# A change to a kernel

A Trainium2 kernel in raw Bass. Each change is traced through the code before it is run; then its result is given, and at the end why.

## The inputs

From the reference program:

~~~python
D_MODEL = 1024
BATCH = 1
SEQ = 512
DEPTH = 1
N_MIXERS = 2
POOL_EXPAND = 2
D_POOL = POOL_EXPAND * D_MODEL
POOL_WINDOWS = (2, 4, 8, 16)
N_POOL_GROUPS = len(POOL_WINDOWS)
POOL_GROUP = D_POOL // N_POOL_GROUPS
HEAD_DIM = 64
N_HEADS = D_MODEL // HEAD_DIM
N_KV = 4
HPG = N_HEADS // N_KV
D_ATT = N_HEADS * HEAD_DIM
D_KV = N_KV * HEAD_DIM
N_BRANCH = 3
CMP_BLOCK = 32
CMP_STRIDE = 16
CMP_HIDDEN = 4 * HEAD_DIM
SEL_BLOCK = 64
SEL_TOPN = 8
WINDOW = 256
Q_BLOCK = 64
NSA_SPLITS = (D_ATT, D_KV, D_KV, D_KV, D_KV, D_KV, D_KV, D_ATT, N_BRANCH * N_HEADS)
NSA_VALUE_SLOTS = (2, 4, 6)
D_NSA_IN = sum(NSA_SPLITS)
N_POOL_LAYERS = (DEPTH + N_MIXERS - 1) // N_MIXERS
N_NSA_LAYERS = DEPTH // N_MIXERS
DN_ALPHA = (2.0 * DEPTH) ** 0.25
DN_BETA = (8.0 * DEPTH) ** -0.25
LN_EPS = 1e-5
NEG_INF = -1e30
FORCE_SCORE = 1e9
CHUNK = 64
MIX_WIDTH = D_MODEL
CONV_W = MIX_WIDTH // 2
LRU_W = MIX_WIDTH - CONV_W
N_CONV_HEADS = 8
N_LRU_HEADS = 8
CONV_HD = CONV_W // N_CONV_HEADS
def setup_inputs(seed=0):
    out = dict(first_inputs(seed))
    for name, value in second_inputs(seed + 1).items():
        if name != "x":
            out[name + "_2"] = value
    return out
def setup_inputs(seed=0):
    import zlib
    import numpy as np
    out = dict(_drawn_inputs(seed))
    spreads = {}
    factors = {'pool_scale': 8.0,
     'norm1_g_2': 5.534,
     'conv_b_b_2': 3.409,
     'b_r_2': 21.672,
     'b_i_2': 8.0,
     'gn_a_2': 52.439,
     'gn_b_2': 59.463,
     'norm2_g_2': 25.721,
     'final_g_2': 25.55}
    for name, (base, spread) in spreads.items():
        noise = np.random.default_rng([zlib.crc32(name.encode()), seed]).standard_normal(out[name].shape)
        drawn = base * np.exp(spread * noise) if base else spread * noise
        out[name] = __import__('jax').numpy.asarray(drawn.astype(out[name].dtype))
    for name, factor in factors.items():
        out[name] = (out[name] * factor).astype(out[name].dtype)
    return out
~~~

## The kernel

This version passes the check below. Parts that the changes do not touch are left out, as marked.

~~~python
import concourse.bass as bass
from concourse import mybir
from contextlib import ExitStack
P = 128
T = 512
NT = T // P
DM = 1024
KD = DM // P
WINDOWS = (2, 4, 8, 16)
NG = len(WINDOWS)
GC = 4
PAD = 16
# ... lines 13 to 25 left out
LATE = dict(zip((*range(0, 4), *range(4, 80, 3), *range(92, 123, 2)),
                [(1, 0, n) for n in range(2, 6)] + [(2, 1, n) for n in range(6)] + [(1, 1, n) for n in range(6)]
                + [(1, half, n) for half in range(2) for n in (6, 7)] + [(2, 1, 6), (2, 1, 7)]
                + [(2, 0, n) for n in range(8)] + [(3, half, n) for half in range(2) for n in range(8)]))
# ... lines 30 to 37 left out
NIN = NG * 8
NWO = 16
NRES = 6
NSEQ = NIN + NWO - NRES
FIRST2 = NIN + NWO
NJ = 4
LAST = NJ - 1
NSPLIT = 5 * LAST + 2
REST = T - P
XR, GR, GCT, XA, GB = range(5)
# ... lines 48 to 53 stand in the diff
RING = 8
PLACES = (108, 116, 124, 132, 32, 148, 40, 48)
STEPS = NT * HEADS
REST_MEAN = 24
SLOTS = HEADS * TOPK
LN_EPS = 1e-5
EPS = 1e-6
ALPHA = 2.0 ** 0.25
LOWEST = -3.0e38
C_C, C_SCALE = 0, 8
C_CONVA, C_CONVB = 24, 36
C_CBB, C_BR, C_BI, C_LAM, C_GNA, C_GNB, NPAR = 52, 56, 60, 64, 68, 72, 76
def mixers_and_peer(nc, x, xT, par, ln_g, ln_b, w_in, w_grp, w_out, w_ada, b_ada, norm1, w_in2,
# ... lines 67 to 69 left out
    with ExitStack() as ctx:
        def sb(name, shape, dt=f32):
            return ctx.enter_context(nc.sbuf_tensor(name, shape, dt))
        def sem(name):
            return ctx.enter_context(nc.semaphore(name))
        XRES = (nc.sbuf_base + 31) // 32 * 32
        xres = sb("xres", [P, NT, DM])
        ADA = (nc.sbuf_base + 31) // 32 * 32
        ada = sb("ada", [P, 6, DM])
        LNW = (nc.sbuf_base + 31) // 32 * 32
        lnw = sb("lnw", [P, 2, DM])
        ident = sb("ident", [P, P])
# ... lines 82 to 88 left out
        stats = sb("stats", [P, 17])
# ... lines 90 to 94 left out
        arena = sb("arena", [P, 156 * KB])
        def view(kb, n):
            at = int(kb * KB)
            return arena[:, at:at + n]
# ... lines 99 to 123 left out
        wres_hl = parts("wres_hl", 76, 4, DM)
        wres2_hl = parts("wres2_hl", 60, NRES - 4, DM)
        h1tmp = view(108, 2 * DM).rearrange("p (a f) -> p a f", a=2)
        junk1 = view(118.375, DM)
        h1T_hl = parts("h1T_hl", 0, KD, T)
        wout2 = view(60, KD * DM).rearrange("p (k f) -> p k f", k=KD)
        yT = view(92, 2 * NJ * T).rearrange("p (t k f) -> p t k f", t=NT, k=2 * NJ)
        tmp = [view(108 + 2.015625 * i, T + 4) for i in range(15)]
        xrp, cx, rt, iu, den, aa, om, hh, gg, gcs, vp, ya, sqa, sqb, rn = tmp
        sq_hi = nc.alloc_sbuf_tensor_at("sq_hi", [P, 2, T], f32r, offset=LNW)
        sq_lo = nc.alloc_sbuf_tensor_at("sq_lo", [P, 2, T], f32r, offset=LNW + DM * 4)
        bdr = view(140, NJ * P).rearrange("p (j f) -> p j f", j=NJ)
        bdi = view(142, NJ * P).rearrange("p (j f) -> p j f", j=NJ)
        xtmp = view(140, DM)
        w_last = {GCT: view(148, DM), XA: view(152, DM), GB: view(52, DM)}
        h1_first = view(56, KD * P).rearrange("p (k t) -> p k t", k=KD)
        h1_rest = view(40, KD * REST).rearrange("p (k t) -> p k t", k=KD)
        gc1 = sqa1 = lnw[:, 1, 640:640 + REST]
        vp1 = view(140, REST + 2)
        rn1 = view(140, REST)
        ya1 = view(142, REST)
        wq = view(0, KD * DM).rearrange("p (h k f) -> p h k f", h=HEADS, k=KD)
        outb = view(76, DM)
        lastb = view(80, DM)
        diag = view(56, RING * P).rearrange("p (r f) -> p r f", r=RING)
        h2 = view(92, NT * DM).rearrange("p (t f) -> p t f", t=NT)
        cur = lnw[:, 1, 0:2 * NKEYS].rearrange("p (c n) -> p c n", c=2)
        cand = lnw[:, 1, 256:512].rearrange("p (a b) -> p a b", a=TOPK)
        gate, dots, acts = (lnw[:, 1, 512 + 32 * i:544 + 32 * i].rearrange("p (e n) -> p e n", e=2) for i in range(3))
        idxf = lnw[:, 1, 608:624]
# ... lines 154 to 159 stand in the diff
        h2next = junk2 = ada[:, 4, :]
        coef = stats[:, 4:6]
        fing = ada[:, 1, :]
        def slot(n):
            return view(PLACES[n % RING], 2 * DM)
        def hl_of(n):
            if NSEQ <= n < FIRST2:
                i = n - NSEQ
                return wres_hl[:, i, :, :] if i < 4 else wres2_hl[:, i - 4, :, :]
# ... lines 169 to 172 left out
        def raw_of(n):
            if NSEQ <= n < FIRST2:
                i = n - NSEQ
                return view((76 + 8 * i if i < 4 else 60 + 8 * (i - 4)) + 4, DM)
            r = n % WSLOTS
            if r < WSLOTS - 1:
                return view(32 + 8 * r + 4, DM)
            return lnw[:, 1, :] if n < NSEQ else view(152, DM)
# ... lines 181 to 193 left out
        topv = sb("topv", [P, 2, TOPK])
        topi = sb("topi", [P, 2, TOPK], u32)
# ... lines 196 to 206 left out
        ps = [ctx.enter_context(nc.psum_tensor(f"ps{i}", [P, T], f32)) for i in range(8)]
        par_in, bada_in, x_in, ln_in = map(sem, ("par_in", "bada_in", "x_in", "ln_in"))
        xT_in = [sem(f"xT_in{i}") for i in range(KD)]
# ... lines 210 to 220 left out
        bd_in, keys_in, wout2_in, fing_in = map(sem, ("bd_in", "keys_in", "wout2_in", "fing_in"))
# ... lines 222 to 238 left out
        lam_exp, lam_one, lam_ln, lrate_ready = map(sem, ("lam_exp", "lam_one", "lam_ln", "lrate_ready"))
        bd_zero = sem("bd_zero")
        last_in = {s: sem(f"last_in{s}") for s in (GCT, XA, GB)}
        h1_whole = sem("h1_whole")
# ... lines 243 to 245 left out
        xr_copied, gg_ready, gc_copied, sig_ready, sq_ready = map(
            sem, ("xr_copied", "gg_ready", "gc_copied", "sig_ready", "sq_ready"))
        sqhi_ready, sqlo_ready = sem("sqhi_ready"), sem("sqlo_ready")
        cx_ready, yb_ready, ya_ready, yT_ready = map(sem, ("cx_ready", "yb_ready", "ya_ready", "yT_ready"))
        v_ready = sem("v_ready")
        tanh_ready = sem("tanh_ready")
        om_ready, om_root = sem("om_ready"), sem("om_root")
        var_ready, row_ready, root_ready = sem("var_ready"), sem("row_ready"), sem("root_ready")
        late_sq = sem("late_sq")
        rn_ready = sem("rn_ready")
        h2n_ready = sem("h2n_ready")
        y2_mm, y2_read, h2_ready, h2_tr, h2T_ready = map(
            sem, ("y2_mm", "y2_read", "h2_ready", "h2_tr", "h2T_ready"))
        q_mm, q_copied, score_mm, score_ready = map(sem, ("q_mm", "q_copied", "score_mm", "score_ready"))
        arr = [sem(f"arr{r}") for r in range(RING)]
        slot_free = sem("slot_free")
        pool_go = sem("pool_go")
# ... lines 263 to 268 stand in the diff
        out_ready, out_stored = sem("out_ready"), sem("out_stored")
        inv_ready, last_scaled, low_half, high_half = map(sem, ("inv_ready", "last_scaled", "low_half", "high_half"))
        COLUMNS = {None: slice(0, T), 0: slice(0, P), 1: slice(P, T)}
        def root_of(n):
            return rn if n % 2 == 0 else den
        def query_out(h):
            return ps[6 + h % 2][:, 2 * NKEYS:2 * NKEYS + P]
        def score_out(h, c):
            return ps[6 + c][:, h % 2 * NKEYS:(h % 2 + 1) * NKEYS]
        block = ctx.enter_context(nc.Block())
        def row_on_all(row):
            return row.rearrange("(a n) -> a n", a=1).to_broadcast([P, DM])
        @block.sync
        def _(sp):
            def load_chunk(n):
# ... lines 284 to 288 left out
                if n < NIN:
                    src = w_in[n // 8, n % 8, :, :]
                elif n < FIRST2:
                    src = w_out[n - NIN, :, :]
                else:
                    src = w_in2[(n - FIRST2) // 5, (n - FIRST2) % 5, :, :]
                sp.dma_start(raw_of(n), src).then_inc(raw_arrival(n)[0], 16)
# ... lines 296 to 310 left out
            sp.dma_start(pars[:, :], par).then_inc(par_in, 16)
# ... lines 312 to 318 left out
            for t in range(NT):
                sp.dma_start(xres[:, t, :], x[t * P:(t + 1) * P, :]).then_inc(x_in, 16)
# ... lines 321 to 326 left out
            sp.dma_start(lnw[:, 0, :], row_on_all(ln_g)).then_inc(ln_in, 16)
            sp.dma_start(lnw[:, 1, :], row_on_all(ln_b)).then_inc(ln_in, 16)
# ... lines 329 to 339 left out
            sp.dma_start(keys.rearrange("p h n -> p (h n)"), keysT).then_inc(keys_in, 16)
# ... lines 341 to 346 left out
            for s, after in ((GB, 5 * LAST - 1), (GCT, 5 * LAST), (XA, 5 * LAST)):
                sp.wait_ge(w_mm, mm_count(FIRST2 + after))
                sp.dma_start(w_last[s], w_in2[LAST, s, :, :]).then_inc(last_in[s], 16)
            sp.wait_ge(w_mm, mm_count(FIRST2 + NSPLIT - 1))
            sp.wait_ge(h1_whole, 3)
            for n, h in enumerate((0, 2)):
                c = slice(h * DM, (HEADS if n else 2) * DM)
                sp.dma_start(wq.rearrange("p h k f -> p (h k f)")[:, c], w_q[:, c]).then_inc(wq_in[n], 16)
            sp.wait_ge(out_ready, 2 * NT - 2)
            sp.wait_ge(arr[RING - 1], 16 * (STEPS * TOPK // RING))
            sp.dma_start(out[0:(NT - 1) * P, :].rearrange("(t p) f -> p t f", p=P),
                         xres[:, 0:NT - 1, :]).then_inc(out_stored, 16)
# ... lines 359 to 362 left out
        def _(pool):
            nc.gpsimd.memset(ident[:, :], 0.0).then_inc(consts, 1)
# ... lines 365 to 381 left out
            nc.gpsimd.memset(ada[:, :, :], 0.0).then_inc(ada_zero, 1)
# ... lines 383 to 385 left out
            pool.wait_ge(x_hi, KD)
# ... lines 387 to 411 left out
        def _(pe):
            mm = nc.tensor.matmul
# ... lines 414 to 417 left out
            def chunk_mm(dst, w, x_hl, x_ready=None, halves=None):
                for k in range(KD):
# ... lines 420 to 425 left out
                    if halves is not None and k % (KD // 2) == 0:
                        pe.wait_ge(halves, 2 * NT - 1 + k // (KD // 2))
                    c = slice(k * P, (k + 1) * P)
                    last = split_mm(dst[:, :], (w[:, 0, c], w[:, 1, c]), (x_hl[:, k, 0, :], x_hl[:, k, 1, :]),
                                    k == 0, k == KD - 1)
                last.then_inc(w_mm, 1)
# ... lines 432 to 434 left out
            def sum_ada(p):
# ... lines 436 to 442 left out
                mm(ada_bank(p)[:, :], lhsT=ones, rhs=ada_part(p), start=True, stop=True).then_inc(acc_mm, 1)
            for g in range(NG):
# ... lines 445 to 452 left out
                for d in range(GC):
                    for c in range(GC):
# ... lines 455 to 457 left out
                        last = split_mm(ps[d][:, :], (wgrp_hi[:, c, f], wgrp_lo[:, c, f]),
                                        (pooled_hi[:, c, :], pooled_lo[:, c, :]), c == 0, c == GC - 1)
                    last.then_inc(grp_mm, 1)
            def wout_mm(c, t, first, final):
                bank = ps[4 * (c // 8) + t]
                w = hl_of(NIN + c)
                for i in range(2):
                    k, f = 2 * (c % 8) + i, slice(i * T, (i + 1) * T)
                    tok = slice(t * P, (t + 1) * P)
                    last = split_mm(bank[:, :], (yin_hi[:, k, tok], yin_lo[:, k, tok]), (w[:, 0, f], w[:, 1, f]),
                                    first and i == 0, final and i == 1)
                return last
            for c in range(NWO - NRES):
# ... lines 471 to 479 left out
                for t in range(NT):
                    if c == 0:
                        pe.wait_ge(yin_ready, NKP - NT + t + 1)
                    last = wout_mm(c, t, c % 8 == 0, c == 7)
                last.then_inc(w_mm, 1)
            def transpose_h1(t):
                for b in range(2):
                    pe.wait_ge(h1_ready, 2 * t + b + 1)
                    for k in range(4 * b, 4 * b + 4):
                        last = nc.tensor.transpose(ps[4 * b + t][:, (k % 4) * P:(k % 4 + 1) * P],
                                                   h1tmp[:, t % 2, k * P:(k + 1) * P], ident[:, :])
                    last.then_inc(h1_tr, 1)
            for t in range(NT):
                for c in range(NWO - NRES, NWO):
                    if t == 0:
                        pe.wait_ge(lo_ready, NIN + c + 1)
                    last = wout_mm(c, t, False, c == NWO - 1)
                    if t >= 2 and c == NWO - NRES:
                        transpose_h1(t - 2)
                last.then_inc(yout_mm, 1)
# ... lines 500 to 507 left out
            def head_means(n):
                pe.wait_ge(vconsts, 1)
                pe.wait_ge(sq_ready, n + 1)
                if n >= 2:
                    pe.wait_ge(rn_ready, n - 1)
# ... lines 513 to 522 left out
            def last_mm(s, h1, ks):
                for k in ks:
                    part = mm(ps[s][:, 0:h1.shape[-1]], lhsT=w_last[s][:, k * P:(k + 1) * P], rhs=h1[:, k, :],
                              start=k == 0, stop=k == KD - 1)
                if ks[-1] == KD - 1:
                    part.then_inc(w_mm, 1)
            read_by = {XR: xr_copied, GR: gg_ready, GCT: gc_copied, XA: v_ready, GB: ya_ready}
            for j in range(NJ):
                for s in range(5):
                    n = FIRST2 + 5 * j + s
                    if j == LAST and s >= GCT:
                        pe.wait_ge(last_in[s], 16)
                        pe.wait_ge(h1_whole, 1)
# ... lines 536 to 549 left out
                    if s == GR:
                        pe.wait_ge(bd_in, 64)
                        pe.wait_ge(cx_ready, j + 1)
                        if j:
                            pe.wait_ge(rn_ready, 2 * j)
                        else:
                            pe.wait_ge(ada_scaled, 4)
                        mm(ps[5][:, :], lhsT=bdr[:, j, :], rhs=cx[:, 0:T], start=True, stop=True).then_inc(gates_mm, 1)
                        mm(ps[6][:, :], lhsT=bdi[:, j, :], rhs=cx[:, 0:T], start=True, stop=True).then_inc(gates_mm, 1)
            def wout2_mm(t, half, n):
                bank = ps[Y2_BANK[t] + half]
                k = W_OUT2_ORDER[n]
                last = mm(bank[:, :], lhsT=yT[:, t, k, :], rhs=wout2[:, k, half * T:(half + 1) * T],
                          start=n == 0, stop=n == KD - 1)
                if n == KD - 1:
                    last.then_inc(y2_mm, 1)
            pe.sem_inc(slot_free, RING - 3)
            pe.wait_ge(yT_ready, 2 * NJ - 2)
# ... lines 568 to 571 left out
            pe.wait_ge(gg_ready, NJ)
            for n in range(2):
                wout2_mm(0, 1, n)
            head_means(2 * NJ - 2)
            head_means(2 * NJ - 1)
            for n in range(2, 6):
                wout2_mm(0, 1, n)
            pe.wait_ge(yT_ready, 2 * NJ)
            for half in range(2):
# ... lines 581 to 589 stand in the diff
                                               src[:, k * P:(k + 1) * P], ident[:, :])
                last.then_inc(h2_tr, 1)
            def query(h, dst):
                for k in range(KD):
                    last = mm(dst, lhsT=wq[:, h % HEADS, k, :],
                              rhs=h2T[:, k, :], start=(k == 0), stop=(k == KD - 1))
                last.then_inc(q_mm, 1)
            def score(h):
                for c in range(2):
                    r = slice(DKH * c, DKH * c + DKH)
# ... lines 600 to 626 stand in the diff
            pe.wait_ge(ya_ready, NJ)
            last_mm(GB, h1_rest, range(2))
            pe.wait_ge(w_mm, NSEQ + 5 * NJ + 2)
            pe.sem_inc(slot_free, 1)
            last_mm(GB, h1_rest, range(2, KD))
            pe.wait_ge(score_ready, 4)
            pe.wait_ge(wq_in[1], 16)
            query(2, query_out(2))
            pe.wait_ge(w_mm, NSEQ + 5 * NJ + 3)
            pe.sem_inc(slot_free, 2)
            pe.wait_ge(gc_copied, NJ + 1)
# ... lines 638 to 640 left out
            def expert_step(t, e, later=False):
                h = e + 2
                for n in range(TOPK):
                    pe.wait_ge(diag_ready, t * (HEADS * TOPK) + TOPK * e + n + 1)
                    for half in range(2):
                        last = mm(ps[half][:, :], lhsT=diag[:, n % RING, :],
                                  rhs=slot(n)[:, DM + half * T:DM + (half + 1) * T],
                                  start=(e == 0 and n == 0), stop=(e == HEADS - 1 and n == TOPK - 1))
                        if e == HEADS - 1 and n == TOPK - 1 and half == 0:
                            last.then_inc(tile_mm, 1)
                    last.then_inc(slot_free, 1)
                    if n == 1 and not (later and e == 0):
                        if h == HEADS:
                            pe.wait_ge(h2T_ready, 2 * t + 4)
                        pe.wait_ge(score_ready, 2 * HEADS * t + 2 * h)
# ... lines 656 to 659 left out
                    if n == 6 and h == HEADS - 1 and later:
                        pe.wait_ge(h2_ready, 3)
# ... lines 662 to 666 left out
                    if later and TOPK * e + n in LATE:
# ... lines 668 to 670 left out
                        if product == (1, 1, 0):
                            pe.wait_ge(v_ready, NJ + 1)
                        if product == (1, 0, 6):
                            pe.wait_ge(yT_ready, 2 * NJ + 2)
                        if product == (2, 0, 0):
                            pe.wait_ge(rn_ready, 2 * NJ + 2)
                        if product == (3, 0, 0):
                            pe.wait_ge(h2T_ready, 4)
                        wout2_mm(*product)
                    if later and TOPK * e + n == REST_MEAN:
                        pe.wait_ge(sq_ready, 2 * NJ + 1)
                        mm(ps[4][:, 0:REST], lhsT=headmean, rhs=sqa1, start=True, stop=True).then_inc(norm_mm, 1)
# ... lines 683 to 690 left out
        def _(act):
            def hi_part(n):
                act.wait_ge(*raw_arrival(n))
                nc.scalar.copy(hl_of(n)[:, 0, :], raw_of(n)).then_inc(hi_ready, 1)
            act.addr_align(FETCH, offset=ACT_SLOT)
            act.wait_ge(first_in, 16)
            nc.scalar.copy(hl_of(0)[:, 0, 0:T], raw_of(0)[:, 0:T]).then_inc(first_hi, 1)
            for k in range(KD):
                if k == 3:
                    act.wait_ge(*raw_arrival(0))
                    nc.scalar.copy(hl_of(0)[:, 0, T:], raw_of(0)[:, T:]).then_inc(hi_ready, 1)
                act.wait_ge(xT_in[max(k // 2 * 2, min(k, 1))], 16)
                nc.scalar.copy(xT_hl[:, k, 0, :], xT_s[:, k, :]).then_inc(x_hi, 1)
            hi_part(1)
            act.wait_ge(par_in, 16)
            nc.scalar.activation(cact[:, :], pars[:, C_C:C_C + KD], ACT.Silu).then_inc(cact_ready, 1)
            act.wait_ge(vconsts, 1)
            def grp_hi_parts(g, *chunks):
                for c in chunks:
# ... lines 710 to 712 left out
                    nc.scalar.copy(wgrp_hi[:, c, :], wgrp[:, c, :]).then_inc(grp_hi, 1)
                    act.wait_ge(m_ready, GC * g + c + 1)
                    nc.scalar.copy(pooled_hi[:, c, :], pooled[:, c, :]).then_inc(grp_hi, 1)
            for g in range(NG):
                for s in range(GC):
# ... lines 718 to 721 left out
                    nc.scalar.copy(upad[:, s, PAD:], ps[s][:, :]).then_inc(u_ready, 1)
# ... lines 723 to 728 left out
                for s in range(GC):
# ... lines 730 to 738 left out
                    if g == 2 and s < SPLIT_SUMS:
                        act.wait_ge(ada_acc, 2 * s + 2)
                        nc.scalar.copy(ada_hi[:, s, :], ada_part(s)).then_inc(adahi_ready, 1)
            def yin_hi_part(c):
                act.wait_ge(yin_ready, c + 1)
                nc.scalar.copy(yin_hi[:, c, :], yin[:, c, :]).then_inc(yin_hi_ready, 1)
# ... lines 745 to 749 left out
            def copy_ada(p, nth):
                act.wait_ge(acc_mm, nth)
                nc.scalar.copy(ada_part(p), ada_bank(p)[:, :]).then_inc(ada_copied, 1)
# ... lines 753 to 757 left out
            def root_of_squares(row, junk, nth):
# ... lines 759 to 761 left out
                nc.scalar.activation(stats[:, 14:15], stats[:, 14:15], ACT.Sqrt, scale=1.0 / DM,
                                     bias=stats[:, 15:16]).then_inc(root_ready, 1)
# ... lines 764 to 769 left out
            for t in range(NT):
                act.wait_ge(var_ready, t + 1)
                nc.scalar.activation(stats[:, 13:14], stats[:, 13:14], ACT.Sqrt,
                                     bias=stats[:, 16:17]).then_inc(root_ready, 1)
# ... lines 774 to 786 left out
            def head_root(n, part=None):
                c = COLUMNS[part]
                act.wait_ge(norm_mm, n + 1 if part != 1 else 2 * NJ + 1)
                if n >= 2:
                    act.wait_ge(yT_ready, n - 1)
                nc.scalar.activation(root_of(n)[:, c], ps[7 - n % 2][:, c], ACT.Sqrt,
                                     bias=stats[:, 15:16]).then_inc(rn_ready, 1)
# ... lines 794 to 796 left out
            def gelu_gate(j):
                if j:
                    act.wait_ge(yT_ready, 2 * j - 1)
                nc.scalar.activation(gg[:, 0:T], ps[GR][:, :], ACT.Gelu).then_inc(gg_ready, 1)
            for j in range(NJ):
                act.wait_ge(w_mm, NSEQ + 5 * j + XR + 1)
                nc.scalar.copy(xrp[:, 3:3 + T], ps[XR][:, :]).then_inc(xr_copied, 1)
# ... lines 804 to 820 left out
                act.wait_ge(w_mm, NSEQ + 5 * j + GCT + 1)
                ca = slice(0, P if j == LAST else T)
                nc.scalar.copy(gcs[:, ca], ps[GCT][:, ca]).then_inc(gc_copied, 1)
# ... lines 824 to 834 left out
                nc.scalar.activation(sqb[:, 0:T], gg[:, 0:T], ACT.Square).then_inc(sq_ready, 1)
                if j < LAST:
                    nc.scalar.activation(sq_hi[:, 0, :], gg[:, 0:T], ACT.Square).then_inc(sqhi_ready, 1)
# ... lines 838 to 847 left out
            def copy_h2T(nth, bank):
                act.wait_ge(h2_tr, nth)
                for b in range(2):
                    nc.scalar.copy(h2T[:, 4 * b:4 * b + 4, :],
                                   ps[bank + b][:, :].rearrange("p (k f) -> p k f", k=4)).then_inc(h2T_ready, 1)
            def copy_q(h, src, nth):
                act.wait_ge(q_mm, nth)
                nc.scalar.copy(qT[:, h % 2, :], src).then_inc(q_copied, 1)
            def copy_score(h):
                act.wait_ge(score_mm, h + 1)
                for c in range(2):
                    nc.scalar.copy(cur[:, c, :], score_out(h, c)).then_inc(score_ready, 1)
            def square_half(row, half, nth, junk=junk2):
                if nth is not None:
                    act.wait_ge(row_ready, nth)
                c = slice(half * T, (half + 1) * T)
                nc.scalar.activation(junk[:, c], row[:, c], ACT.Square, accum_out=stats[:, 13 + half:14 + half])
                act.drain()
                if half == 0:
                    nc.scalar.activation(stats[:, 12:13], stats[:, 13:14], ACT.Identity, scale=1.0 / DM,
                                         bias=stats[:, 15:16])
            def root_of_halves():
# ... lines 870 to 887 stand in the diff
            late_rows = {55: 1, 85: 2, 129: 3}
            late_roots = {56: (1, 1)}
            def rest_square():
                act.wait_ge(ya_ready, NJ + 1)
                nc.scalar.activation(sqa1, ya1, ACT.Square).then_inc(sq_ready, 1)
            def rest_root():
                act.wait_ge(norm_mm, 2 * NJ + 2)
                act.wait_ge(ya_ready, NJ + 1)
                nc.scalar.activation(rn1, ps[4][:, 0:REST], ACT.Sqrt, bias=stats[:, 15:16]).then_inc(rn_ready, 1)
            def copy_h2_ahead(row):
                nc.scalar.copy(h2next, row).then_inc(h2n_ready, 1)
            def late_square(t):
                act.wait_ge(row_ready, NT + 2 + t)
                nc.scalar.activation(xtmp, xres[:, t, :], ACT.Square, accum_out=stats[:, t - 1:t]).then_inc(late_sq, 1)
            def late_root(low, high):
                act.drain()
                nc.scalar.activation(stats[:, low - 1:high], stats[:, low - 1:high], ACT.Sqrt, scale=1.0 / DM,
                                     bias=stats[:, 15:16]).then_inc(root_ready, high - low + 1)
            def act_step(step, parity):
                for n in range(TOPK):
# ... lines 908 to 932 left out
                    if n == 7:
                        act.wait_ge(score_mm, step + 3)
                        for c in range(2):
                            nc.scalar.copy(cur[:, c, :], score_out(parity, c)).then_inc(score_ready, 1)
                    if (parity, n) == (1, 2):
                        with act.If_eq(copied, 16):
                            act.wait_ge(h2_tr, tile + 1)
                            act.sem_inc(act_go, 1)
                            act.wait_ge(h2_ready, 5)
# ... lines 942 to 980 left out
            nc.scalar.activation(lastb[:, T:], lastb[:, T:], ACT.Copy, scale=stats[:, 14:15]).then_inc(high_half, 1)
# ... lines 982 to 984 left out
        def _(dve):
            tt, ts, stt = nc.vector.tensor_tensor, nc.vector.tensor_scalar, nc.vector.scalar_tensor_tensor
# ... lines 987 to 1030 left out
            def ada_half(b):
# ... lines 1032 to 1035 left out
                for k in range(ADA_K):
                    w, ck = adaring[:, b % ADA_RING, k, :], cact[:, ADA_K * (b % 2) + k:ADA_K * (b % 2) + k + 1]
                    dve.drain()
                    last = stt(dst, w, ck, dst, ALU.mult, ALU.add)
                last.then_inc(ada_acc, 1)
            def ada_scale(p, nth, norm):
                dve.wait_ge(acc_mm, nth)
                c = slice(p % 2 * ADA_W, (p % 2 + 1) * ADA_W)
                stt(ada_part(p), ada_bank(p)[:, :], 1.0, norm[:, c], ALU.add, ALU.mult).then_inc(ada_scaled, 1)
            def window(g, s):
# ... lines 1046 to 1048 left out
                src, shift = upad[:, s, :], 1
                for i in range(g + 1):
# ... lines 1051 to 1053 left out
                    src, shift = dst, 2 * shift
# ... lines 1055 to 1065 left out
            def split_grp(g, c):
                for n, (dst, src, hi) in enumerate(((wgrp_lo, wgrp, wgrp_hi), (pooled_lo, pooled, pooled_hi))):
                    dve.wait_ge(grp_hi, 2 * GC * g + 2 * c + n + 1)
                    last = tt(dst[:, c, :], src[:, c, :], hi[:, c, :].bitcast(f32), ALU.subtract)
                last.then_inc(grp_lo, 1)
# ... lines 1071 to 1130 left out
            def first_half(t):
                row = xres[:, t, 0:T]
# ... lines 1133 to 1154 left out
            for t in range(NT):
                dve.wait_ge(yout_mm, t + 1)
                row, h1 = xres[:, t, :], h1tmp[:, t % 2, :]
# ... lines 1158 to 1166 left out
                stt(row, row, stats[:, 13:14], lnw[:, 1, :], ALU.mult, ALU.add).then_inc(row_ready, 1)
# ... lines 1168 to 1172 left out
                for b in range(2):
                    c = slice(b * T, (b + 1) * T)
                    stt(h1[:, c], h1[:, c], stats[:, 14:15], ada[:, 0, c], ALU.mult, ALU.add).then_inc(h1_ready, 1)
# ... lines 1176 to 1186 left out
            def par(col, j):
                return pars[:, col + j:col + j + 1]
            def head_norm(n, part=None):
                j, c = n // 2, COLUMNS[part]
                tiles = slice(c.start // P, c.stop // P)
                y, gn, k = (gg, C_GNB, NJ + j) if n % 2 == 0 else (ya, C_GNA, j)
                dve.wait_ge(rn_ready, n + 1 if part != 1 else n + 3)
                r = root_of(n)[:, c]
                nc.vector.reciprocal(r, r)
# ... lines 1196 to 1201 stand in the diff
            def whole(dst, ks, tok):
                tt(dst[:, ks, :], h1T_hl[:, ks, 0, tok].bitcast(f32), h1T_hl[:, ks, 1, tok].bitcast(f32),
                   ALU.add).then_inc(h1_whole, 1)
            def first_h2():
                row, hrow = xres[:, 0, :], h2[:, 0, :]
                for half in range(2):
                    c = slice(half * T, (half + 1) * T)
                    dve.wait_ge(y2_mm, half + 1)
# ... lines 1210 to 1219 stand in the diff
            def square_lo(n):
                dve.wait_ge(sq_ready, n + 1)
                dve.wait_ge(sqhi_ready, n + 1)
                tt(sq_lo[:, n % 2, :], (sqb if n % 2 == 0 else sqa)[:, 0:T], sq_hi[:, n % 2, :].bitcast(f32),
                   ALU.subtract).then_inc(sqlo_ready, 1)
            for j in range(NJ):
                if j:
                    next_lo(5 * j + 2)
                    square_lo(2 * j - 2)
                    square_lo(2 * j - 1)
                dve.wait_ge(xr_copied, j + 1)
                w = C_CONVB + 4 * j
                c = cx[:, 0:T]
                ts(c, xrp[:, 0:T], pars[:, w:w + 1], par(C_CBB, j), ALU.mult, ALU.add)
                for k in range(1, 4):
                    dve.drain()
                    last = stt(c, xrp[:, k:k + T], pars[:, w + k:w + k + 1], c, ALU.mult, ALU.add)
                last.then_inc(cx_ready, 1)
                next_lo(5 * j + 3)
                if j:
                    head_norm(2 * j - 2)
                    head_norm(2 * j - 1)
                if j == 1:
                    whole(h1_first, slice(0, KD), slice(0, P))
# ... lines 1244 to 1252 left out
                dve.wait_ge(w_mm, NSEQ + 5 * j + XA + 1)
                dve.wait_ge(gc_copied, j + 1)
                n = P if j == LAST else T
                tt(vp[:, 2:2 + n], gcs[:, 0:n], ps[XA][:, 0:n], ALU.mult).then_inc(v_ready, 1)
                dve.drain()
                if j == LAST:
# ... lines 1259 to 1262 left out
                for k in range(1, 3):
                    dve.drain()
                    stt(ca, vp[:, k:k + n], pars[:, w + k:w + k + 1], ca, ALU.mult, ALU.add)
# ... lines 1266 to 1268 left out
                dve.drain()
                nc.vector.tensor_tensor_scan(h, a, u, 0.0, ALU.mult, ALU.add)
                dve.drain()
                dve.wait_ge(gg_ready, j + 1)
                tt(y, y, h, ALU.mult).then_inc(yb_ready, 1)
                dve.wait_ge(w_mm, NSEQ + 5 * j + GB + 1)
                tt(ca, ca, ps[GB][:, 0:n], ALU.mult).then_inc(ya_ready, 1)
            whole(h1_rest, slice(0, 4), slice(P, T))
            head_norm(2 * NJ - 2, 0)
# ... lines 1278 to 1284 stand in the diff
                    half = 1 - piece if t == 2 else piece
                    c = slice(half * T, (half + 1) * T)
                    if t > 1 and piece == 0:
                        dve.wait_ge(late_sq, t - 1)
                    dve.wait_ge(y2_mm, 2 * t + piece + 1)
                    last = tt(xtmp[:, c], ps[Y2_BANK[t] + half][:, :], ada[:, 2, c], ALU.mult)
                    if piece == 1:
                        last.then_inc(y2_read, 1)
                if piece == 2:
                    dve.drain()
                    tt(row, row, xtmp, ALU.add).then_inc(row_ready, 1)
                if piece == 3:
                    dve.drain()
                    tt(hrow, row, ada[:, 4, :], ALU.mult)
                if piece == 4:
                    if t < 3:
                        low, high = ((0, 1), (1, 3))[t - 1]
                        dve.wait_ge(root_ready, 2 * NT + 1 + high)
                        nc.vector.reciprocal(stats[:, low:high], stats[:, low:high])
                    dve.drain()
                    stt(hrow, hrow, stats[:, t - 1:t], ada[:, 3, :], ALU.mult, ALU.add).then_inc(h2_ready, 1)
            def rest_piece(piece):
                w = C_CONVA + 3 * LAST
                if piece == 0:
                    dve.wait_ge(gc_copied, NJ + 1)
                    dve.wait_ge(w_mm, NSEQ + 5 * NJ + 2)
                    nc.vector.tensor_copy(vp1[:, 0:2], vtail[:, :])
                    tt(vp1[:, 2:2 + REST], gc1, ps[XA][:, 0:REST], ALU.mult).then_inc(v_ready, 1)
# ... lines 1313 to 1323 left out
                if piece == 5:
                    dve.wait_ge(rn_ready, 2 * NJ + 2)
                    nc.vector.reciprocal(rn1, rn1)
                if piece == 6:
                    dve.drain()
                    stt(yT[:, 1:NT, LAST, :], ya1.rearrange("p (t f) -> p t f", f=P), par(C_GNA, LAST),
                        rn1.rearrange("p (t f) -> p t f", f=P), ALU.mult, ALU.mult).then_inc(yT_ready, 1)
            cf = cand.rearrange("p a b -> p (a b)")
            def key_piece(c, piece):
                row = cur[:, c, :]
# ... lines 1334 to 1368 left out
            def index_piece(piece, to):
                dve.drain()
                if piece == 0:
                    tt(hot, abf[:, :, :].unsqueeze(3).to_broadcast([P, TOPK, 2, TOPK]),
                       iota16[:, :].unsqueeze(1).unsqueeze(1).to_broadcast([P, TOPK, 2, TOPK]), ALU.is_equal)
                if piece == 1:
                    tt(hot, hot, topf[:, :, :].unsqueeze(1).to_broadcast([P, TOPK, 2, TOPK]), ALU.mult)
# ... lines 1376 to 1384 left out
                dve.drain()
            def pick(r, onehot, n, to):
                tt(onehot, abf[:, r, :].unsqueeze(3).to_broadcast([P, EIGHT, 2, n]),
                   iota16[:, 0:n].unsqueeze(1).unsqueeze(1).to_broadcast([P, EIGHT, 2, n]), ALU.is_equal)
                dve.drain()
                tt(onehot, onehot, topf[:, :, 0:n].unsqueeze(1).to_broadcast([P, EIGHT, 2, n]), ALU.mult)
                dve.drain()
                nc.vector.tensor_reduce(idxf[:, r], onehot.rearrange("p k c a -> p k (c a)"), AX.X, ALU.add)
                dve.drain()
# ... lines 1394 to 1404 stand in the diff
                stt(left, topi[:, 0, 0:1], float(NKEYS), topi[:, 1, 1:2], ALU.mult, ALU.add)
                stt(right, topi[:, 0, 1:2], float(NKEYS), topi[:, 1, 0:1], ALU.mult, ALU.add)
                tt(up, topv[:, 0, 0:1], topv[:, 1, 1:2], ALU.add)
                dve.drain()
                tt(right, right, left, ALU.subtract)
# ... lines 1410 to 1415 stand in the diff
                nc.vector.max(best[:, low], grid)
                for c in range(2):
                    ts(topf[:, c, low], topi[:, c, low], float(NKEYS) if c == 0 else 1.0, None, ALU.mult)
                dve.drain()
                nc.vector.max_index(bpos[:, low], best[:, low], grid)
                dve.drain()
                positions(low, 3)
                pick(low, hot8, EIGHT, slice(2, EIGHT))
            def next_eight():
# ... lines 1425 to 1431 stand in the diff
                dve.drain()
                for c in range(2):
                    nc.vector.max_index(topi[:, c, high], topv[:, c, high], left[c])
                tt(cand, topv[:, 0, :].unsqueeze(2).to_broadcast([P, TOPK, TOPK]),
                   topv[:, 1:2, :].to_broadcast([P, TOPK, TOPK]), ALU.add)
                dve.drain()
                for c in range(2):
                    ts(topf[:, c, high], topi[:, c, high], float(NKEYS) if c == 0 else 1.0, None, ALU.mult)
                pair_piece(2)
# ... lines 1441 to 1445 left out
            def gate_piece(piece, to):
                plus, minus = tanhs[:, 0, :], tanhs[:, 1, :]
                if piece == 0:
# ... lines 1449 to 1451 left out
                    nc.vector.reciprocal(minus, minus)
# ... lines 1453 to 1466 left out
            def output(t, piece):
                c = slice(piece % 2 * T, (piece % 2 + 1) * T)
                if piece < 2:
# ... lines 1470 to 1473 left out
                    tt(outb[:, c], ps[piece][:, :], ada[:, 5, c], ALU.mult).then_inc(tile_read, 1)
                elif piece < 4:
                    dve.drain()
                    last = tt(outb[:, c], outb[:, c], xres[:, t, c], ALU.add)
                    if piece == 3 or isinstance(t, int):
                        last.then_inc(row_ready, 1)
                else:
# ... lines 1481 to 1483 left out
                    stt(xres[:, t, c], outb[:, c], stats[:, 14:15], fing[:, c], ALU.mult, ALU.mult).then_inc(out_ready, 1)
# ... lines 1485 to 1490 left out
            def two_steps(s0):
                for e in range(2):
                    step = s0 + e
                    for n in range(TOPK):
# ... lines 1495 to 1499 left out
                        if e == 0 and n < 4:
                            with dve.If_eq(pairs, 0):
                                if n == 0:
                                    dve.wait_ge(score_ready, 4)
# ... lines 1504 to 1520 left out
                        if n == 9:
                            dve.wait_ge(score_ready, 2 * step + 6)
# ... lines 1523 to 1540 left out
            with dve.Fori(0, STEPS // 2, 1) as i:
# ... lines 1542 to 1551 left out
                done = dve.snap(before, min_val=0, max_val=NT - 1)
# ... lines 1553 to 1558 left out
            nc.vector.reciprocal(stats[:, 14:15], stats[:, 14:15]).then_inc(inv_ready, 1)
            dve.drain()
            stt(lastb[:, 0:T], outb[:, 0:T], stats[:, 14:15], fing[:, 0:T], ALU.mult, ALU.mult).then_inc(low_half, 1)
# ... lines 1562 to 1610 left out
~~~

## The check

Each version is built for the chip and then run in the instruction-level simulator with its race detector on. The run must end, and the outputs must be finite and agree with the reference within bounds. A version can fail by a data race, a semaphore race, a deadlock, NaN or inf, wrong values, a read of memory that it has not written, or a refusal by the build. The simulator fills memory that was never written with NaN and refuses most reads of bytes that still belong to an earlier tile.

## Change 1, to the kernel above

~~~diff
--- before.py
+++ after.py
@@ -48,6 +48,7 @@
 HEADS = 8
 TOPK = 16
 EIGHT = 8
+QUARTER = 32
 FOUND = (0, 1, 2, EIGHT)
 NKEYS = 128
 DKH = 64
@@ -154,6 +155,7 @@
         keys = view(144, HEADS * NKEYS).rearrange("p (h n) -> p h n", h=HEADS)
         h2T = lnw[:, 0, :].rearrange("p (k f) -> p k f", k=KD)
         qT = ada[:, 0, 0:2 * P].rearrange("p (a t) -> p a t", a=2)
+        shiftT = lnw[:, 1, 0:KD * QUARTER].rearrange("p (k f) -> p k f", k=KD)
         hot = ada[:, 0, 256:768].rearrange("p (k c a) -> p k c a", k=TOPK, c=2)
         rest = ada[:, 0, 768:1024]
         hot8 = ada[:, 0, 256:384].rearrange("p (k c a) -> p k c a", k=EIGHT, c=2)
@@ -263,6 +265,9 @@
         vec_go = sem("vec_go")
         act_go = sem("act_go")
         half_tr = sem("half_tr")
+        raw_ready, raw_tr, rawT_ready = sem("raw_ready"), sem("raw_tr"), sem("rawT_ready")
+        shift_tr, shiftT_ready, qs_mm, qs_copied = map(sem, ("shift_tr", "shiftT_ready", "qs_mm", "qs_copied"))
+        cur_read, shift_mm, shift_ready = map(sem, ("cur_read", "shift_mm", "shift_ready"))
         best_ready, half_tanh, idx_ready = map(sem, ("best_ready", "half_tanh", "idx_ready"))
         dots_done, diag_ready = sem("dots_done"), sem("diag_ready")
         tile_mm, tile_read = sem("tile_mm"), sem("tile_read")
@@ -581,9 +586,6 @@
                 for n in range(6, 8):
                     wout2_mm(0, half, n)
             mm(ps[7][:, P:T], lhsT=headmean, rhs=sqb[:, P:T], start=True, stop=True).then_inc(norm_mm, 1)
-            pe.wait_ge(gc_copied, NJ)
-            pe.wait_ge(h1_whole, 3)
-            last_mm(GCT, h1_rest, range(6))
             def transpose_h2(src, bank):
                 for k in range(KD):
                     last = nc.tensor.transpose(ps[bank + k // 4][:, (k % 4) * P:(k % 4 + 1) * P],
@@ -600,27 +602,53 @@
                     last = mm(score_out(h, c), lhsT=qT[r, h % 2, :], rhs=keys[r, h % HEADS, :],
                               start=True, stop=True)
                 last.then_inc(score_mm, 1)
-            for b in range(2):
-                pe.wait_ge(h2_ready, b + 1)
-                for k in range(4 * b, 4 * b + 4):
-                    last = nc.tensor.transpose(ps[b][:, (k % 4) * P:(k % 4 + 1) * P],
+            def transpose_first(half):
+                for k in range(4 * half, 4 * half + 4):
+                    last = nc.tensor.transpose(ps[half][:, (k % 4) * P:(k % 4 + 1) * P],
                                                h2[:, 0, k * P:(k + 1) * P], ident[:, :])
-                last.then_inc(half_tr if b == 0 else h2_tr, 1)
+                return last
+            def shift_out(c):
+                return ps[5][:, 2 * NKEYS + c * NKEYS:2 * NKEYS + (c + 1) * NKEYS]
+            for k in range(KD):
+                last = nc.tensor.transpose(ps[5][:, k * QUARTER:(k + 1) * QUARTER],
+                                           ada[0:QUARTER, 3, k * P:(k + 1) * P], ident[0:QUARTER, 0:QUARTER])
+            last.then_inc(shift_tr, 1)
+            pe.wait_ge(raw_ready, 1)
+            transpose_first(0).then_inc(raw_tr, 1)
+            pe.wait_ge(gc_copied, NJ)
+            pe.wait_ge(h1_whole, 3)
+            last_mm(GCT, h1_rest, range(1))
             pe.wait_ge(wq_in[0], 16)
+            pe.wait_ge(shiftT_ready, 1)
+            for k in range(KD):
+                last = mm(ps[6][:, 3 * P:3 * P + QUARTER], lhsT=wq[:, 0, k, :], rhs=shiftT[:, k, :],
+                          start=(k == 0), stop=(k == KD - 1))
+            last.then_inc(qs_mm, 1)
+            pe.wait_ge(raw_ready, 2)
+            transpose_first(1).then_inc(raw_tr, 1)
             pe.wait_ge(keys_in, 16)
             for k in range(KD):
                 if k % 4 == 0:
-                    pe.wait_ge(h2T_ready, k // 4 + 1)
+                    pe.wait_ge(rawT_ready, k // 4 + 1)
                 last = mm(ps[0][:, 0:P], lhsT=wq[:, 0, k, :], rhs=h2T[:, k, :], start=(k == 0), stop=(k == KD - 1))
             last.then_inc(q_mm, 1)
-            last_mm(GCT, h1_rest, range(6, 7))
+            pe.wait_ge(qs_copied, 1)
+            for c in range(2):
+                r = slice(DKH * c, DKH * c + DKH)
+                last = mm(shift_out(c), lhsT=qT[r, 1, :], rhs=keys[r, 0, :], start=True, stop=True)
+            last.then_inc(shift_mm, 1)
             pe.wait_ge(q_copied, 1)
             pe.wait_ge(rn_ready, 2 * NJ + 1)
             score(0)
-            last_mm(GCT, h1_rest, range(7, KD))
+            last_mm(GCT, h1_rest, range(1, KD))
+            for b in range(2):
+                pe.wait_ge(h2_ready, b + 1)
+                transpose_first(b).then_inc((half_tr, h2_tr)[b], 1)
+            pe.wait_ge(v_ready, NJ)
+            last_mm(XA, h1_rest, range(2))
+            pe.wait_ge(h2T_ready, 2)
             query(1, ps[1][:, 0:P])
-            pe.wait_ge(v_ready, NJ)
-            last_mm(XA, h1_rest, range(KD))
+            last_mm(XA, h1_rest, range(2, KD))
             pe.wait_ge(q_copied, 2)
             pe.wait_ge(score_ready, 2)
             score(1)
@@ -870,18 +898,31 @@
                 act.drain()
                 nc.scalar.activation(stats[:, 14:15], stats[:, 14:15], ACT.Sqrt, scale=1.0 / DM,
                                      bias=stats[:, 12:13]).then_inc(root_ready, 1)
-            for half in range(2):
-                square_half(xres[:, 0, :], half, NT + 1 + half, xtmp)
+            def copy_first(half, done):
+                nc.scalar.copy(h2T[:, 4 * half:4 * half + 4, :],
+                               ps[half][:, :].rearrange("p (k f) -> p k f", k=4)).then_inc(done, 1)
+            square_half(xres[:, 0, :], 0, NT + 1, xtmp)
+            act.wait_ge(shift_tr, 1)
+            nc.scalar.copy(shiftT, ps[5][:, 0:KD * QUARTER].rearrange("p (k f) -> p k f", k=KD)).then_inc(shiftT_ready, 1)
+            act.wait_ge(raw_tr, 1)
+            copy_first(0, rawT_ready)
+            square_half(xres[:, 0, :], 1, NT + 2, xtmp)
             root_of_halves()
+            act.wait_ge(raw_tr, 2)
+            copy_first(1, rawT_ready)
+            act.wait_ge(qs_mm, 1)
+            nc.scalar.copy(qT[:, 1, :], ps[6][:, 3 * P:3 * P + 1].to_broadcast([P, P])).then_inc(qs_copied, 1)
             head_root(2 * NJ - 2, 1)
+            copy_q(0, ps[0][:, 0:P], 1)
+            act.wait_ge(shift_mm, 1)
+            nc.scalar.copy(cur, ps[5][:, 2 * NKEYS:].rearrange("p (c n) -> p c n", c=2)).then_inc(shift_ready, 1)
             for b in range(2):
                 act.wait_ge(*((half_tr, 1), (h2_tr, 1))[b])
-                nc.scalar.copy(h2T[:, 4 * b:4 * b + 4, :],
-                               ps[b][:, :].rearrange("p (k f) -> p k f", k=4)).then_inc(h2T_ready, 1)
-            copy_q(0, ps[0][:, 0:P], 1)
+                copy_first(b, h2T_ready)
             act.wait_ge(w_mm, NSEQ + 5 * NJ + 1)
             nc.scalar.copy(gc1, ps[GCT][:, 0:REST]).then_inc(gc_copied, 1)
             copy_q(1, ps[1][:, 0:P], 2)
+            act.wait_ge(cur_read, 2)
             copy_score(1)
             act.wait_ge(best_ready, 1)
             nc.scalar.activation(best[:, :], best[:, :], ACT.Tanh, scale=0.5).then_inc(half_tanh, 1)
@@ -1196,6 +1237,13 @@
                 dve.drain()
                 stt(yT[:, tiles, k, :], y[:, c].rearrange("p (t f) -> p t f", f=P), par(gn, j),
                     r.rearrange("p (t f) -> p t f", f=P), ALU.mult, ALU.mult).then_inc(yT_ready, 1)
+            def rest_inverse(c):
+                dve.wait_ge(rn_ready, 2 * NJ + 1)
+                nc.vector.reciprocal(rn[:, c], rn[:, c])
+            def rest_scale():
+                dve.drain()
+                stt(yT[:, 1:NT, 2 * NJ - 1, :], gg[:, P:T].rearrange("p (t f) -> p t f", f=P), par(C_GNB, LAST),
+                    rn[:, P:T].rearrange("p (t f) -> p t f", f=P), ALU.mult, ALU.mult).then_inc(yT_ready, 1)
             def next_lo(i):
                 if i < NSPLIT:
                     lo_part(FIRST2 + i)
@@ -1210,10 +1258,11 @@
                     last = tt(xtmp[:, c], ps[half][:, :], ada[:, 2, c], ALU.mult)
                     dve.drain()
                     tt(row[:, c], row[:, c], xtmp[:, c], ALU.add).then_inc(row_ready, 1)
+                    dve.drain()
+                    tt(hrow[:, c], row[:, c], ada[:, 4, c], ALU.mult).then_inc(raw_ready, 1)
                 last.then_inc(y2_read, 1)
-                dve.drain()
-                tt(hrow, row, ada[:, 4, :], ALU.mult)
                 inverse_root(14, 2 * NT + 1)
+                dve.wait_ge(raw_tr, 2)
                 for half in range(2):
                     c = slice(half * T, (half + 1) * T)
                     stt(hrow[:, c], hrow[:, c], stats[:, 14:15], ada[:, 3, c], ALU.mult, ALU.add).then_inc(h2_ready, 1)
@@ -1278,7 +1327,7 @@
             head_norm(2 * NJ - 1, 0)
             whole(h1_rest, slice(4, KD), slice(P, T))
             first_h2()
-            head_norm(2 * NJ - 2, 1)
+            rest_inverse(slice(P, 2 * P))
             def h2_piece(t, piece):
                 row, hrow = xres[:, t, :], h2[:, t, :]
                 if piece < 2:
@@ -1394,11 +1443,15 @@
                 nc.vector.tensor_copy(idx[:, 0, to], idxf[:, to]).then_inc(idx_ready, 1)
             def first_eight():
                 low, grid = slice(0, EIGHT), cf[:, 0:EIGHT * EIGHT]
+                dve.wait_ge(shift_ready, 1)
                 for c in range(2):
-                    nc.vector.max(topv[:, c, low], score_out(0, c))
+                    stt(cur[:, c, :], score_out(0, c), stats[:, 14:15], cur[:, c, :], ALU.mult, ALU.add).then_inc(score_ready, 1)
                 dve.drain()
                 for c in range(2):
-                    nc.vector.max_index(topi[:, c, low], topv[:, c, low], score_out(0, c))
+                    nc.vector.max(topv[:, c, low], cur[:, c, :])
+                dve.drain()
+                for c in range(2):
+                    nc.vector.max_index(topi[:, c, low], topv[:, c, low], cur[:, c, :])
                 dve.drain()
                 stt(idx[:, 0, 0:1], topi[:, 0, 0:1], float(NKEYS), topi[:, 1, 0:1], ALU.mult, ALU.add).then_inc(idx_ready, 1)
                 up, left, right, turn = (tanhs[:, 0, n:n + 1] for n in range(4))
@@ -1410,6 +1463,8 @@
                 stt(turn, topv[:, 0, 1:2], topv[:, 1, 0:1], up, ALU.add, ALU.is_gt)
                 dve.drain()
                 stt(idx[:, 0, 1:2], right, turn, left, ALU.mult, ALU.add).then_inc(idx_ready, 1)
+                rest_inverse(slice(2 * P, T))
+                rest_scale()
                 tt(grid.rearrange("p (a b) -> p a b", a=EIGHT), topv[:, 0, low].unsqueeze(2).to_broadcast([P, EIGHT, EIGHT]),
                    topv[:, 1:2, low].to_broadcast([P, EIGHT, EIGHT]), ALU.add)
                 dve.drain()
@@ -1425,7 +1480,7 @@
                 low, high = slice(0, EIGHT), slice(EIGHT, TOPK)
                 left = [rest[:, c * NKEYS:(c + 1) * NKEYS] for c in range(2)]
                 for c in range(2):
-                    nc.vector.match_replace(left[c], topv[:, c, low], score_out(0, c), LOWEST).then_inc(score_ready, 1)
+                    nc.vector.match_replace(left[c], topv[:, c, low], cur[:, c, :], LOWEST).then_inc(cur_read, 1)
                 dve.drain()
                 for c in range(2):
                     nc.vector.max(topv[:, c, high], left[c])
~~~

### Trace

1. The diff, in order.
 - Adds `QUARTER = 32`.
 - Adds `shiftT` on `lnw[:, 1, 0:256]`.
 - Adds ten semaphores for the raw/shift path.
 - PE: removes six GCT steps and their two waits. It adds 8 transposes of `ada[0:32, 3]` into ps5, a shift query in ps6 columns 384:416, shift scores in ps5 columns 256:512, raw transposes in ps0/ps1, later real transposes, and split GCT and XA chains.
 - ACT: adds `copy_first`, the shiftT, shift-query and shift-score copies, and a `cur_read` wait.
 - DVE: adds `rest_inverse` and `rest_scale`. `first_h2` signals raw halves, and `head_norm(6, 1)` is split. `first_eight` forms scores in `cur`, and `next_eight` reads `cur`.

2. Algebra. h2 = raw·inv + shift, with inv per token, so score = inv·score(raw) + score(shift). In `stt(cur, score_out(0, c), stats[:, 14:15], cur, mult, add)` the output partitions are tokens and stats[14] is per token. Shift is the same on every partition of `ada[:, 3, :]`, so one column of the shift query broadcast to 128 gives equal rows. The forms match.

3. ada transposes. The input is [32, 128] and the identity [32, 32], so the output is [128, 32] at columns 32k. The last k = 7 covers 224:256. shiftT[:, k, :] reads the same layout. Does anything order `ada[:, 3]` before PE? PE has passed `yT_ready >= 8`, which DVE raises after waiting for ACT's late `rn_ready`, well after the ada phase on both engines. The ada writers' own lines are partly left out. Nothing printed contradicts this order.

4. ps5's earlier use. `gates_mm` products of j = 3 are read by ACT before the scan input exists. yT 8 follows the scan, so the transposes find ps5 free. ACT copies 0:256 after `shift_tr`. PE writes 256:512 only after `qs_copied`, itself after that copy. ACT reads it after `shift_mm`. No cross-engine meeting on ps5.

5. shiftT lies on bytes of `sq_lo` and `cur`. sq_lo starts at LNW + 4096 bytes, that is lnw[:, 1]. Its readers are earlier head-mean matmuls, and the PE page says matmuls complete in program order, so `shift_tr` covers them. ACT writes `cur` after `shift_mm`, which follows the last shiftT read. gc1 begins at 640 and cand at 256. Ordered.

6. ps6 columns 384:416. The head mean of n = 7 is in ps6 and was read before yT 8. The eight-step chain has no other `start=True` in ps6 inside it, so no bits are cleared midway. ACT reads column 384 before `q_copied` 1, and score(0), the next ps6 writer, waits for that. For ps7, score(0) also waits for `rn_ready` 9, the read of columns 128:512.

7. ps0 and ps1. raw_ready 1 follows DVE's read of ps0 and `raw_ready` 2 that of ps1. PE transposes only afterwards. The query writes ps0 after `rawT_ready` 1, when ACT has copied ps0. Real transposes into ps0 come after `q_copied` 1, and into ps1 after `rawT_ready` 2. query(1) into ps1 waits for `h2T_ready` 2. No overlap.

8. h2T is written twice. Raw is read by the first query. ACT overwrites half 0 after `half_tr` 1, which PE issues after that query. h2 itself is rewritten by DVE after `raw_tr` 2. Closed.

9. Deadlock by hand. ACT: square 0, shift_tr, raw_tr 1, square 1, root, raw_tr 2, qs_mm, head_root, q_mm 1, shift_mm, half_tr, h2_tr, w_mm. PE before raw_tr 2 needs wq_in[0], shiftT_ready and raw_ready 2. DVE gives both raw signals without needing the root. DVE then takes root_ready and raw_tr 2 and gives h2_ready. PE's shift_mm needs qs_copied, already given. PE's h2 transposes need h2_ready 1 and 2, given. `rest_inverse` needs rn_ready 9, which ACT reaches after qs_mm, q_mm not being required. No cycle.

10. Could the `cur_read` wait close a cycle with Tanh? Formerly score(1) waited for `score_ready` 2 from match_replace, and ACT's copy_score(1) stood before Tanh, so ACT already depended on `next_eight`. Now stt gives score_ready 1 and 2, and match_replace gives cur_read 1 and 2. copy_score(1) gives 3 and 4, matching later waits for 4. The overwrite of `cur` follows both reads.

11. qT[:, 1, :] holds the shift query. copy_q(1) waits for q_mm 2, issued after the shift scores. Safe.

12. `rest_scale` now runs after idx_ready 1 and 2. May gathers overwrite gg or rn? gg is tmp[8], starting at 124.125 KB. rn is tmp[13], at 134.2 KB. Slots 0 and 1 cover 108 to 124. Slot 2 starts at 124 but needs the next index, raised by `pick` after rest_scale. `FOUND = (0, 1, 2, EIGHT)` agrees. yT index 7 equals NJ + LAST, tiles 1:4, with the same gain column C_GNB. Both halves of rn are inverted and a drain precedes use. Clear.

13. DVE reading score_out(0, c) needs score_mm 1. The old `first_eight` opened with the same PSUM reads, so its wait is in a caller left out. The new stt has one PSUM tensor, one SBUF tensor and a fp32 scalar, which is legal.

14. Split chains. GCT k = 0 then 1..7, XA 0..1 then 2..7: the `w_mm` increment comes only with k = 7, and no other start hits ps2 or ps3 between. v_ready 4 precedes XA.

15. The two shift scores. c = 0 uses partitions 0:64 and c = 1 uses 64:128, with no wait between, and both write ps5, at columns 256:384 and 384:512. `score` puts its two in ps6 and ps7. The Trainium skill's PSUM page says different row tiles must not write one bank at once, and software must keep them apart. On silicon this is a real risk. The bytes are disjoint and both are on PE's queue, whose matmuls the TensorE page calls ordered in start and end. Whether the check reports a same-engine row-tile pair is not shown.

16. Weighing. Waits, counts, layouts and aliases all close. The riskiest new access is the pair in step 15. If anything fails, it would be a bank conflict there. The bytes are disjoint and queue order on PE stands between them, so the forecast leans to a pass with reduced confidence.

Verdict before the run: it passes the check (chance of passing: 62 in 100).

### Result

The version failed with a data race.

~~~text
RaceCondition: Single-core race (core 0)
WRITE(arena) without proper synchronization with prior op READ(arena) which is PE instruction #1872, but this WRITE is only synchronized with PE instructions through #1870.
Prior Instruction I-2685 :  PE Matmult out=[dt.float32@ps1_set:[[512, 128], [1, 512]]] in=[dt.float32@arena_set+18944:[[39936, 128], [1, 512]], dt.float32@arena_set+23936:[[39936, 128], [1, 128]]] start_tensor_calc=False stop_tensor_calc=True tile_size=(128, 128) tile_position=(0, 0)  update:S[y2_mm]++1
Current Instruction I-6147 : DVE TensorTensor out=[dt.float32@arena_set+23552:[[39936, 128], [1, 512]]] in=[dt.float32@xres_set:[[4096, 128], [1, 512]], dt.float32@ada_set+4096:[[6144, 128], [1, 512]]] op=AluOpType.mult  update:S[raw_ready]++1
~~~

## Trying a fix

The write is DVE's half 0 product `tt(hrow[:, c], row[:, c], ada[:, 4, c], ALU.mult)` in `first_h2`: arena element 23552 is 92 KB, where `h2` starts and where `yT` starts too. Tile 0 of `yT`, eight blocks of 128, fills the same 1024 columns as `h2[:, 0, :]`. The unfinished read is PE #1872, updating `y2_mm`. Its 23936 is 23552 + 3·128, so `yT[:, 0, 3, :]`; its 18944 is `wout2` at 15360 plus 3·1024 + 512, so half 1. Half 0 of the product, ending at #1870, gives `y2_mm` 1, all that DVE has waited for. The old whole-row multiply stood after the loop, behind `y2_mm` 2; the change moved it inside. The first `hrow` write needs `y2_mm` 2. Waiting just before it leaves the half 0 row sum and `row_ready` early and keeps both raw signals. Half 1 already waits for 2.

~~~diff
--- before.py
+++ after.py
@@ -1260,4 +1260,6 @@
                     tt(row[:, c], row[:, c], xtmp[:, c], ALU.add).then_inc(row_ready, 1)
                     dve.drain()
+                    if half == 0:
+                        dve.wait_ge(y2_mm, 2)
                     tt(hrow[:, c], row[:, c], ada[:, 4, c], ALU.mult).then_inc(raw_ready, 1)
                 last.then_inc(y2_read, 1)
~~~

Both half products of tile 0 are finished before DVE writes any byte of `hrow`, so no read of `yT[:, 0]` remains. No cycle arises: PE issues half 1 before it waits for `raw_ready`, and those matmuls need only `yT_ready` 8, given before `first_h2`. No count changes. The risks are faults that the stop at this race hid: the two shift scores from different row tiles in ps5, the reuse of ps5 and `lnw[:, 1]`, and left-out waits. A pass is somewhat likelier than not. Chance of passing: 72 in 100.

The patched version failed with a data race.

~~~text
PsumBankConflict: PSUM bank conflict (core 0): PE WRITE(ps5) and the earlier PE WRITE(ps5) both use PSUM bank 5, partitions 0-31, and nothing orders them: the earlier instruction is PE instruction #1907 and engine PE is only synchronized with PE instructions through #1898. PSUM collision: two Tensor Engine matmuls from different row tiles (stationary operands at SBUF partitions 0 and 64, tiling mode 64x128) write the same PSUM bank quadrant (partitions 0-127 and 0-127) without ordering. The PE array runs different row tiles of one tiling mode concurrently; on trn2 this is NRT error 1004 (PSUM_COLLISION) at 4 or more fp32 columns per matmul and silently wrong sums at 1-2 columns. Order the two with a semaphore wait, or put them on different banks. (neuron-cc's scheduler fences such pairs, in a pass concourse does not run; Tile serializes the accesses to each PSUM bank.)
[cut]
~~~

### A second try, on top of the first

The run shows the first fault gone: the check now passes the `hrow` write and stops at one that the race hid, named in step 15. The message, cut at its end, has two PE writes of ps5 from row tiles at partitions 0 and 64. They are the change's `mm(shift_out(c), ...)` loop: c = 0 reads `qT[0:64]`, PE #1907, and c = 1 reads `qT[64:128]`. Both outputs lie in bank 5, at columns 256:384 and 384:512, and PE is only synchronized through #1898. Step 15's queue order does not keep row tiles apart; `score` avoids this with ps6 and ps7. Another bank, or a wait or an explicit drain between the two, repairs it. The wait needs no guess at what a further bank holds. Each matmul then raises `shift_mm`, so ACT's copy must wait for 2.

~~~diff
--- before.py
+++ after.py
@@ -636,6 +636,7 @@
             for c in range(2):
                 r = slice(DKH * c, DKH * c + DKH)
-                last = mm(shift_out(c), lhsT=qT[r, 1, :], rhs=keys[r, 0, :], start=True, stop=True)
-            last.then_inc(shift_mm, 1)
+                if c == 1:
+                    pe.wait_ge(shift_mm, 1)
+                mm(shift_out(c), lhsT=qT[r, 1, :], rhs=keys[r, 0, :], start=True, stop=True).then_inc(shift_mm, 1)
             pe.wait_ge(q_copied, 1)
             pe.wait_ge(rn_ready, 2 * NJ + 1)
@@ -915,5 +916,5 @@
             head_root(2 * NJ - 2, 1)
             copy_q(0, ps[0][:, 0:P], 1)
-            act.wait_ge(shift_mm, 1)
+            act.wait_ge(shift_mm, 2)
             nc.scalar.copy(cur, ps[5][:, 2 * NKEYS:].rearrange("p (c n) -> p c n", c=2)).then_inc(shift_ready, 1)
             for b in range(2):
~~~

PE waits for c = 0 to finish before c = 1 enters ps5, and the second increment is ordered after that wait, so neither semaphore race nor cycle arises. ACT is the only other printed waiter and gets its count of 2. `score` stays on two banks, and the 32-row transposes into ps5 are all from one row tile and finished before `qs_copied`. What could still fail is later: `cur`, the rewritten `h2T`, the left-out waits or the values. A pass is likelier than not. Chance of passing: 75 in 100.

The patched version passed the check.

The run confirms that both conflicts are gone and that no further fault shows in the check; the patched version was not run on a chip. It cures both. The wait on `y2_mm` 2 gives up the overlap of half 0's raw product with the half-1 output product, and the wait between the shift scores gives up running them side by side. The half-by-half row sums and the raw path stay.

## Why change 1 failed

The first write into bytes under a second name must wait for the last reader under the first, where that reader is on another engine. `yT = view(92, 2 * NJ * T)` and `h2 = view(92, NT * DM)` share tile 0.

The second rule is the Trainium skill's PSUM page's: matmuls of different row tiles may not write one bank at the same time, even on disjoint columns. The array runs such tiles of one tiling mode concurrently, so PE's queue order is no protection between them, and a semaphore wait or another bank is.

On a chip nothing orders the first pair either, and the Trainium skill's overview calls unsynced access a real hazard. PE has only two products left while DVE runs two operations first, so whether values would actually change is unclear (not run).

The trace in hindsight. Step 8 went wrong. It says "h2 itself is rewritten by DVE after `raw_tr` 2. Closed", and it looks only at later writes of h2. Step 7 followed the same half-by-half signals, but only for ps0 and ps1. Step 16's claim that the waits and aliases all close is false for the same reason, and its forecast that any failure would be a bank conflict missed the race that came first.

Step 12 misplaces `rn`: it is tmp[14], at about 136.2 KB, and tmp[13] is `sqb`. Its conclusion does not change: `rn` lies in slot 3, which starts at 132 KB, and that slot, like slot 2, needs an index raised only after `rest_scale`.

No step asked who still reads the bytes under `hrow`. The printed `view(92, ...)` of `yT`, the `lhsT=yT[:, t, k, :]` in `wout2_mm`, and the removed whole-row `tt` after the loop would have shown the fault.

Step 15 found the second fault and let it go. It quoted the row-tile rule and then, with step 16, leaned on disjoint bytes and queue order, which that rule does not accept. The run of the first try settles what step 15 left open: the check does report such a pair. The patched version puts a wait on `shift_mm` between the two.

To carry over. When a whole-row write is split and moved inside a loop of partial waits, look up every view over the destination bytes and check that the earlier wait covers the last reader under each name, not only the PSUM half that the piece consumes.
